# A change to a kernel

A Trainium2 kernel in raw Bass. Each change is traced through the code before it is run; then its result is given, and at the end why.

## The inputs

From the reference program:

~~~python
D_MODEL = 2048
BATCH = 1
SEQ = 256
DEPTH = 1
SSM_EXPAND = 2
SSM_D_INNER = SSM_EXPAND * D_MODEL
SSM_HEAD_DIM = 64
SSM_HEADS = SSM_D_INNER // SSM_HEAD_DIM
SSM_GROUPS = 8
SSM_HEADS_PER_GROUP = SSM_HEADS // SSM_GROUPS
SSM_STATE = 128
SSM_CONV = 4
SSM_CHUNK = 256
SSM_CONV_CH = SSM_D_INNER + 2 * SSM_GROUPS * SSM_STATE
ATT_HEAD_DIM = 64
ATT_HEADS = D_MODEL // (2 * ATT_HEAD_DIM)
ATT_QK = 2 * ATT_HEADS * ATT_HEAD_DIM
ATT_V = ATT_HEADS * 2 * ATT_HEAD_DIM
Q_BLOCK = 128
ROPE_THETA = 10000.0
FFN_HIDDEN = (((8 * D_MODEL + 2) // 3 + 255) // 256) * 256
IN_SIZES = (SSM_D_INNER, SSM_CONV_CH, SSM_HEADS, ATT_QK, ATT_QK, ATT_V, D_MODEL, D_MODEL)
IN_TOTAL = sum(IN_SIZES)
NORM_EPS = 1e-6
SUBLN_EPS = 1e-5
kernel_name = "hybrid_gated_ssd_diffattn_swiglu"
_drawn_inputs = setup_inputs
def setup_inputs(seed: int = 0) -> dict:
    key = jax.random.key(seed)
    ks = jax.random.split(key, 24)
    f32 = jnp.float32
    L = DEPTH
    def normal(k, shape, scale):
        return jax.random.normal(k, shape, f32) * scale
    dt0 = jnp.exp(jax.random.uniform(ks[5], (L, SSM_HEADS), f32, math.log(1e-3), math.log(1e-1)))
    return {
        'x': normal(ks[0], (BATCH, SEQ, D_MODEL), 1.0),
        'mix_norm_w': 1.0 + normal(ks[1], (L, D_MODEL), 0.02),
        'w_in': normal(ks[2], (L, D_MODEL, IN_TOTAL), D_MODEL ** -0.5),
        'conv_w': normal(ks[3], (L, SSM_CONV, SSM_CONV_CH), SSM_CONV ** -0.5),
        'conv_b': normal(ks[4], (L, SSM_CONV_CH), 0.02),
        'dt_bias': dt0 + jnp.log(-jnp.expm1(-dt0)),
        'a_log': jnp.log(jax.random.uniform(ks[6], (L, SSM_HEADS), f32, 1.0, 16.0)),
        'd_skip': 1.0 + normal(ks[7], (L, SSM_HEADS), 0.02),
        'ssm_norm_w': 1.0 + normal(ks[8], (L, SSM_D_INNER), 0.02),
        'w_ssm_proj': normal(ks[9], (L, SSM_D_INNER, D_MODEL), SSM_D_INNER ** -0.5),
        'q_norm_w': 1.0 + normal(ks[10], (L, ATT_HEAD_DIM), 0.02),
        'k_norm_w': 1.0 + normal(ks[11], (L, ATT_HEAD_DIM), 0.02),
        'lambda_q1': normal(ks[12], (L, ATT_HEAD_DIM), 0.1),
        'lambda_k1': normal(ks[13], (L, ATT_HEAD_DIM), 0.1),
        'lambda_q2': normal(ks[14], (L, ATT_HEAD_DIM), 0.1),
        'lambda_k2': normal(ks[15], (L, ATT_HEAD_DIM), 0.1),
        'subln_w': 1.0 + normal(ks[16], (L, 2 * ATT_HEAD_DIM), 0.02),
        'w_attn_proj': normal(ks[17], (L, ATT_V, D_MODEL), ATT_V ** -0.5),
        'w_out': normal(ks[18], (L, D_MODEL, D_MODEL), D_MODEL ** -0.5),
        'ffn_norm_w': 1.0 + normal(ks[19], (L, D_MODEL), 0.02),
        'w_ffn_gate': normal(ks[20], (L, D_MODEL, FFN_HIDDEN), D_MODEL ** -0.5),
        'w_ffn_up': normal(ks[21], (L, D_MODEL, FFN_HIDDEN), D_MODEL ** -0.5),
        'w_ffn_down': normal(ks[22], (L, FFN_HIDDEN, D_MODEL), FFN_HIDDEN ** -0.5),
    }
def setup_inputs(seed=0):
    import zlib
    import numpy as np
    out = dict(_drawn_inputs(seed))
    spreads = {}
    factors = {'conv_b': 4.219,
     'd_skip': 8.0,
     'ssm_norm_w': 5.824,
     'q_norm_w': 6.723,
     'k_norm_w': 7.165,
     'lambda_q2': 8.0,
     'subln_w': 7.018,
     'ffn_norm_w': 4.587}
    for name, (base, spread) in spreads.items():
        noise = np.random.default_rng([zlib.crc32(name.encode()), seed]).standard_normal(out[name].shape)
        drawn = base * np.exp(spread * noise) if base else spread * noise
        out[name] = __import__('jax').numpy.asarray(drawn.astype(out[name].dtype))
    for name, factor in factors.items():
        out[name] = (out[name] * factor).astype(out[name].dtype)
    return out
~~~

## The kernel

This version passes the check below. Parts that the changes do not touch are left out, as marked.

~~~python
from contextlib import ExitStack, contextmanager
import concourse.bass as bass
import numpy as np
from concourse import mybir
F32 = mybir.dt.float32
F32R = mybir.dt.float32r
BF16 = mybir.dt.bfloat16
ALU = mybir.AluOpType
ACT = mybir.ActivationFunctionType
AX = mybir.AxisListType.X
P = 128
T = 256
TT = T // P
D = 2048
KD = D // P
DI = 2 * D
KI = DI // P
HS = 64
HP = 64
G = 8
HG = HS // G
NS = 128
TAPS = 4
XBC = DI + 2 * G * NS
NA = 16
DH = 64
STARTED = 2
FF = 5632
KF = FF // P
CW = 512
CT = CW // P
UK = 2
RING = 4
LEAD = 4
UPC = KD // UK
WARM_START, WARM_TILE, WARM_UNIT = 8, 4, 3
H_STEPS = ((4, 5), (6,), (7,), (), (), (), (), ())
H_UNITS = ((2, 3), (4, 5), (6,), (7,), (), (), (), ())
X_PIECES = ((0, 1), (1, 2), (2, 4), (4, 6), (6, 8))
SETS = KD // (2 * UK)
SEVEN = 2
RAWS = 4 * SETS
PRODUCTS = ("P1", "P2", "P3", "P5", "P7", "P6", "P4")
FIRST7 = 4 * SEVEN
AFTER7 = FIRST7 + len(PRODUCTS)
# ... lines 46 to 51 stand in the diff
COL_DT = COL_X + XBC
COL_Q = COL_DT + HS
COL_K = COL_Q + D
COL_V = COL_K + D
COL_GS = COL_V + D
COL_GA = COL_GS + D
NORM_EPS = 1e-6
SUBLN_EPS = 1e-5
LAM_INIT = 0.8 - 0.6 * float(np.exp(-0.3 * 0))
MASKED = -1e30
MAX, SUM, INVERSE, RATIO, SQUARES, SCRATCH, RSTD, ATT_COLUMNS = 0, 4, 8, 12, 14, 16, 18, 32
C_ID, C_TRI, C_MASK_SL, C_MASK_QK, C_ROPE = 0, P, 2 * P, 3 * P, 4 * P
C_ALL = C_ROPE + TT * 2 * DH
R_CONV = 2 * (XBC // P)
R_MIX, R_BIAS = 0, KD
R_FFN, R_SSM = R_BIAS + XBC // P, R_BIAS + XBC // P + KD
R_SUB = R_SSM + KI
R_ALL = R_SUB + 1
def constants():
    c = np.zeros((P, C_ALL), np.float32)
    c[:, C_ID:C_ID + P] = np.eye(P, dtype=np.float32)
    row, col = np.arange(P)[:, None], np.arange(P)[None, :]
    c[:, C_TRI:C_TRI + P] = (row <= col)
    c[:, C_MASK_SL:C_MASK_SL + P] = np.where(row <= col, 0.0, MASKED)
    c[:, C_MASK_QK:C_MASK_QK + P] = np.where(col <= row, 0.0, -MASKED)
    half = DH // 2
    inv = np.float32(10000.0) ** (-np.arange(half, dtype=np.float32) / np.float32(half))
# ... lines 79 to 85 left out
class Tally:
    def __init__(self):
        self.base, self.n, self.slot = 0, 0, 0
    def step(self, k=1):
        self.n += k
        self.slot += k
        return self.base + self.n
    def now(self, k=0):
        return self.base + self.n + k
@contextmanager
def repeat(engine, times, counts):
    before = [t.n for t, _ in counts]
    with engine.Fori(0, times) as i:
        for (t, per), n in zip(counts, before):
            t.base, t.n = i * per + n, 0
# ... lines 101 to 103 left out
    for (t, per), n in zip(counts, before):
        t.base, t.n = 0, n + times * per
def layer(nc, x, mix_norm_w, w_in, conv_w, conv_b, dt_bias, a_log, d_skip, ssm_norm_w, w_ssm_proj,
          q_norm_w, k_norm_w, lambda_q1, lambda_k1, lambda_q2, lambda_k2, subln_w, w_attn_proj,
          w_out, ffn_norm_w, w_ffn_gate, w_ffn_up, w_ffn_down, consts, out):
    ctx = ExitStack()
    with ctx:
        base = -(-nc.sbuf_base // 64) * 64
        def at(name, kb, shape, dtype=F32):
            return nc.alloc_sbuf_tensor_at(name, shape, dtype, offset=base + int(kb * 1024))
        def sem(name):
            return ctx.enter_context(nc.semaphore(name))
        w_raw = at("w_raw", 0, [P, RING, UK, CW])
        w_hi = at("w_hi", 16, [P, RING, UK, CW], F32R)
        w_lo = at("w_lo", 32, [P, RING, UK, CW], F32R)
# ... lines 119 to 144 left out
        v_all = at("v_all", 119, [P, TT, D])
        bc_row = at("bc_row", 135, [P, TT, 2 * G * NS])
        bc = at("bc", 119, [P, 2 * G, T])
        merge_a = at("merge_a", 151, [P, D // CW, TT, CW])
# ... lines 149 to 162 left out
        x_row = at("x_row", 119, [P, TT, D])
# ... lines 164 to 174 left out
        after = at("after", 201, [P, P])
# ... lines 176 to 186 left out
        gate_s = at("gate_s", 167, [P, D // CW, TT, CW])
# ... lines 188 to 190 left out
        x2 = at("x2", 183, [P, TT, D])
# ... lines 192 to 195 left out
        x2_sq = at("x2_sq", 87, [P, TT, D])
# ... lines 197 to 204 left out
        raw_in = [sem(f"raw_in{r}") for r in range(RING)]
        hi_ready = sem("hi_ready")
        lo_ready = sem("lo_ready")
        mm_done = sem("mm_done")
# ... lines 209 to 233 left out
        acs_masked, decay_exp, decay_ready = sem("acs_masked"), sem("decay_exp"), sem("decay_ready")
        after_ready, edge_ready, xdt_end_ready, late_ready = (sem(n) for n in ("after_ready", "edge_ready", "xdt_end_ready", "late_ready"))
        bT_ready, cb_sum, cb_ready = sem("bT_ready"), sem("cb_sum"), sem("cb_ready")
        xs_ready, xs_T, xdt_ready, xrow_ready, skip_ready = (sem(n) for n in (
            "xs_ready", "xs_T", "xdt_ready", "xrow_ready", "skip_ready"))
        z_ready, y_sum, y_gated, y_squared, y_rstd, y_ready, y_T, yT_ready = (sem(n) for n in (
            "z_ready", "y_sum", "y_gated", "y_squared", "y_rstd", "y_ready", "y_T", "yT_ready"))
        y_hi_ready, y_lo_ready, y_added = sem("y_hi_ready"), sem("y_lo_ready"), sem("y_added")
        m_ready, m_T, m_hi_ready, m_lo_ready = sem("m_ready"), sem("m_T"), sem("m_hi_ready"), sem("m_lo_ready")
        x2_in, x2_ready, x2_T, x2_hi_ready, x2_lo_ready = (sem(n) for n in (
            "x2_in", "x2_ready", "x2_T", "x2_hi_ready", "x2_lo_ready"))
        x2_ss, x2_rstd = sem("x2_ss"), sem("x2_rstd")
        s_summed, s_hi_ready, s_lo_ready = sem("s_summed"), sem("s_hi_ready"), sem("s_lo_ready")
        weights_summed, p1_ready, mids_free, gates_summed = (sem(n) for n in ("weights_summed", "p1_ready", "mids_free", "gates_summed"))
        gate_f_ready, a_ready, a_T, a_hi_ready, a_lo_ready = (sem(n) for n in (
            "gate_f_ready", "a_ready", "a_T", "a_hi_ready", "a_lo_ready"))
        early_rows, out_done_act = sem("early_rows"), sem("out_done_act")
        out_ready, out_done = sem("out_ready"), [sem(f"out_done{p}") for p in range(2)]
        block = ctx.enter_context(nc.Block())
        conv_rows = conv_w[0].rearrange("j (m p) -> (j m) p", p=P)
        @block.sync
        def _(sp):
            unit = Tally()
            def load(source, row_tile, col):
                r = unit.slot % RING
                if not (unit.n < RING and isinstance(unit.base, int)):
                    sp.wait_ge(lo_ready, unit.now(1 - RING))
# ... lines 261 to 266 stand in the diff
            def columns(n):
                first, last = X_PIECES[n]
                cut = slice(first * UK * P, last * UK * P)
                sp.dma_start(x_row[:, :, cut], x[0, :, cut].rearrange("(t p) d -> p t d", p=P)).then_inc(x_in[n], 16)
            def other_vectors(u):
                if u < 7:
                    n = (0, 1, 2, 5, 6, 7, 8)[u]
                    vector = (dt_bias, a_log, d_skip, None, None, lambda_q1, lambda_k1, lambda_q2, lambda_k2)[n]
                    sp.dma_start(bcast[:, n], vector[0].partition_broadcast(P)).then_inc(bcast_in, 16)
                else:
                    sp.dma_start(mask_in[:], consts[:, C_MASK_QK:C_MASK_QK + P]).then_inc(tables_in, 16)
                if u < 2:
                    sp.dma_start(rows[0:R_CONV, u], conv_rows[u * R_CONV:(u + 1) * R_CONV, :]).then_inc(rows_in, 16)
                elif u < 6:
                    first, last, vector = ((R_BIAS, R_FFN, conv_b), (R_FFN, R_SSM, ffn_norm_w),
                                           (R_SSM, R_SUB, ssm_norm_w), (R_SUB, R_ALL, subln_w))[u - 2]
                    sp.dma_start(rows[first:last, 2], vector[0].rearrange("(m p) -> m p", p=P)).then_inc(rows_in, 16)
                elif u == 6:
                    sp.dma_start(cst[:], consts[:, C_TRI:C_TRI + 2 * P]).then_inc(const_in, 16)
            for c in range(4):
                for u in range(UPC):
                    if c == 0 and u <= RING:
                        columns(u)
                    load(w_in, u * UK, COL_Q + c * CW)
                    if c == 1:
                        other_vectors(u)
            for first, pairs in ((COL_K, 2), (COL_V, 2)):
                with repeat(sp, pairs, [(unit, 2 * UPC)]) as i:
                    for c in range(2):
                        chunk(w_in, i * (2 * CW) + first + c * CW)
            sp.wait_ge(qk_ready, 2 * D // CW)
            sp.dma_start(wdt[:], w_in[0, :, COL_DT:COL_DT + HS].rearrange("(k p) n -> p k n", p=P)).then_inc(wdt_in, 16)
            for n, first in enumerate((COL_BC, COL_GA)):
                with repeat(sp, 2, [(unit, 2 * UPC)]) as i:
                    for c in range(2):
                        for u in range(UPC):
                            if u in (4, 5):
                                a = u - 4
                                head = 8 * n + 2 * c + a
                                sp.wait_ge(qk_T, i * 4 + max(head - 1, 0) + STARTED)
                                src = qk[:, :, bass.ds(i * 4 + head, 1)].rearrange("p w o t d -> p w (o t) d")
                                sp.dma_start(qk_row[:, a], src).then_inc(row_in[a], 16)
                            load(w_in, u * UK, i * (2 * CW) + first + c * CW)
            with repeat(sp, 2, [(unit, 2 * UPC)]) as i:
                for c in range(2):
                    chunk(w_attn_proj, i * (2 * CW) + c * CW)
            with repeat(sp, G, [(unit, 2 * UPC)]) as i:
                chunk(w_in, i * CW + COL_X)
                chunk(w_in, (i + i) * (CW // 2) + COL_Z)
            with repeat(sp, 2, [(unit, 2 * UPC)]) as i:
                for c in range(2):
                    chunk(w_in, i * (2 * CW) + COL_GS + c * CW)
            sp.wait_ge(y_T, G)
            sp.dma_start(x2[:], x[0].rearrange("(t p) d -> p t d", p=P)).then_inc(x2_in, 16)
            with repeat(sp, 2, [(unit, 4 * UPC)]) as i:
                for c in range(2):
                    chunk(w_ssm_proj, i * (2 * CW) + c * CW, 2 * UPC)
            with repeat(sp, 2, [(unit, 2 * UPC)]) as i:
                for c in range(2):
                    chunk(w_out, i * (2 * CW) + c * CW)
            with repeat(sp, FF // CW, [(unit, OPERANDS)]) as i:
                for s in range(SETS):
                    first, second = 2 * UK * s, 2 * UK * s + UK
                    if s == SEVEN:
                        for source, row in ((w_ffn_gate, first), (w_ffn_up, first), (w_ffn_up, second), (w_ffn_gate, second)):
# ... lines 332 to 346 stand in the diff
            sp.wait_ge(out_ready, TT * c + 1)
            sp.dma_start(out[0, 0:P, c * CW:(c + 1) * CW], out_row[:, c % 2, 0]).then_inc(out_done[c % 2], 16)
            sp.wait_ge(out_ready, TT * c + 3)
            sp.dma_start(out[0, P:T, c * CW + CW // 2:(c + 1) * CW], out_row[:, c % 2, 1, CW // 2:CW]).then_inc(out_done[c % 2], 16)
            for p in range(2):
                sp.wait_ge(out_done[p], 16 * TT * D // CW // 2)
        @block.scalar
        def _(act):
            unit = Tally()
            nc.scalar.dma_start(rows[R_MIX:R_BIAS, 2], mix_norm_w[0].rearrange("(m p) -> m p", p=P)).then_inc(mix_in, 16)
            for n, vector in ((3, q_norm_w), (4, k_norm_w)):
                nc.scalar.dma_start(bcast[:, n], vector[0].partition_broadcast(P)).then_inc(norms_in, 16)
            nc.scalar.dma_start(rope_in[:], consts[:, C_ROPE:].rearrange("p (t w d) -> p t w d", t=TT, w=2)).then_inc(norms_in, 16)
            for stage in (qk_T, scores, prob_ready, wts_ready, wts_T, pv, o_sums, o_T, ya_lo_ready):
# ... lines 361 to 371 stand in the diff
                act.wait_ge(mm_done, unit.now(-LEAD))
            def sums(p):
                return acc[p][:].rearrange("p b (n t) -> p (b n) t", t=T)
            act.wait_ge(mix_T, 1)
            nc.scalar.activation(cols[:, R_MIX:R_BIAS], acc[1][:, 1, 0:KD], ACT.Copy).then_inc(mix_ready, 1)
            act.wait_ge(mix_ready, 1)
            def h_rounded(b):
                act.wait_ge(side_T, b + 1)
                for k in (2 * b, 2 * b + 1):
                    last = nc.scalar.activation(h_hi[:, k], side[:, b % 4, (k % 2) * T:(k % 2 + 1) * T], ACT.Copy,
                                                scale=cols[:, R_MIX + k:R_MIX + k + 1])
                last.then_inc(side_hi, 1)
            for b in range(LEAD):
                h_rounded(b)
                split_hi()
            def chunk_squares(c, first=False, second=False):
                for u in range(UPC):
                    if first:
                        for b in H_STEPS[u]:
                            h_rounded(b)
                    split_hi()
                    if first and u in (4, 5):
                        t = u - 4
                        for n in range(len(X_PIECES)):
                            act.wait_ge(x_in[n], 16)
                        nc.scalar.activation(qk[:, 0, 8 * t:8 * t + 8], x_row[:, t].rearrange("p (a b c) -> p a b c", a=8, b=2),
                                             ACT.Square, accum_out=x_ss[:, t:t + 1]).then_inc(ss_ready, 1)
                    if second and u == 5:
# ... lines 400 to 403 left out
                    if second and u == 6:
# ... lines 405 to 409 left out
                if first:
# ... lines 411 to 414 left out
            chunk_squares(0, first=True)
            chunk_squares(1, second=True)
# ... lines 417 to 419 left out
            with repeat(act, 2, [(unit, 2 * UPC)]) as i:
                for c in range(2):
                    for u in range(UPC):
                        split_hi()
                    chunk_done()
                    for t in range(TT):
                        last = nc.scalar.activation(v_all[:, t, bass.ds(i * (2 * CW) + c * CW, CW)], acc[c][:, t], ACT.Copy,
# ... lines 427 to 431 left out
            def conv_first_taps(source, tile, buf, n):
                return nc.scalar.activation(buf, source, ACT.Identity, bias=cols[:, bass.ds(tile + (R_BIAS + n), 1)],
                                            scale=taps[:, TAPS - 1, bass.ds(tile + n, 1)])
# ... lines 435 to 451 left out
            def output_hi(h):
                act.wait_ge(o_T, h + 1 + STARTED)
                nc.scalar.activation(ya_hi[:, bass.ds(h, 1)].rearrange("p o t -> p (o t)"), side[:, 0, 0:T], ACT.Copy,
                                     scale=subln_scale).then_inc(ya_hi_ready, 1)
            def chunk_with_heads(a):
                for u in range(UPC):
                    split_hi()
# ... lines 459 to 470 left out
            with repeat(act, 2, [(unit, 2 * UPC)]) as i:
                for c in range(2):
                    chunk_with_heads(i * 4 + 2 * c)
                    for t in range(TT):
                        last = nc.scalar.activation(bc_row[:, t, bass.ds(i * (2 * CW) + c * CW, CW)], acc[c][:, t], ACT.Copy,
# ... lines 476 to 485 left out
            for c in range(4):
                for u in range(UPC):
                    split_hi()
# ... lines 489 to 509 left out
            def x_chunk(g, head):
                for u in range(UPC):
                    split_hi()
                    if head and u < 2 * G // CT:
# ... lines 514 to 520 left out
                    if u == 6:
                        if head:
                            act.wait_ge(bc_ready, 2 * G // CT)
                        else:
                            act.wait_ge(cb_sum, g)
                        nc.scalar.activation(bT[:], bc[:, bass.ds(g, 1)].rearrange("p o t -> p (o t)"), ACT.Copy).then_inc(bT_ready, 1)
# ... lines 527 to 530 left out
            def exps(g, hf, head):
# ... lines 532 to 534 left out
                for h4 in range(HG // 2):
                    h = hf * (HG // 2) + h4
                    for t in range(TT):
                        last = nc.scalar.activation(decay[:, h, t], acs_b[:, hf, h4, t * P:(t + 1) * P], ACT.Exp,
                                                    bias=neg_acs[:, t, bass.ds(g * HG + h, 1)])
                last.then_inc(decay_exp, 1)
            def z_chunk(g, head):
                for u in range(UPC):
                    split_hi()
# ... lines 544 to 568 left out
            with repeat(act, G - 1, [(unit, 2 * UPC)]) as i:
                x_chunk(i + 1, False)
                z_chunk(i + 1, False)
            for c in range(4):
                for u in range(UPC):
                    split_hi()
                    if c == 0 and u == 4:
                        tail_squares(G - 1)
                    if c >= 1 and u in (1, 3, 5):
                        n = 3 * (c - 1) + (u - 1) // 2
                        if n < KI // 4:
                            act.wait_ge(yT_ready, G)
                            nc.scalar.activation(y_hi[:, 4 * n:4 * n + 4], yT[:, 4 * n:4 * n + 4], ACT.Copy).then_inc(y_hi_ready, 1)
                chunk_done()
                for t in range(TT):
                    last = nc.scalar.activation(gate_s[:, c, t], acc[c % 2][:, t], ACT.Sigmoid, scale=x_rstd[:, t:t + 1])
                last.then_inc(acc_free[c % 2], 1)
            def merged_hi(c):
                act.wait_ge(m_T, c + 1)
                nc.scalar.activation(m_hi[:, c * CT:(c + 1) * CT], side[:, 2:4].rearrange("p b (n t) -> p (b n) t", t=T),
                                     ACT.Copy).then_inc(m_hi_ready, 1)
            for c in range(4):
                for u in range(2 * UPC):
                    split_hi()
                    if c and u == 3:
                        merged_hi(c - 1)
            def residual_hi(c):
                act.wait_ge(x2_T, c + 1)
                for n in range(CT):
                    k = c * CT + n
                    last = nc.scalar.activation(x2T_hi[:, k], side[:, 2:4].rearrange("p b (n t) -> p (b n) t", t=T)[:, n],
                                                ACT.Copy, scale=cols[:, R_FFN + k:R_FFN + k + 1])
# ... lines 601 to 607 stand in the diff
                        residual_hi(c - 1)
            def product_hi(i):
                act.wait_ge(a_T, i + 1)
                nc.scalar.activation(a_hi[:, bass.ds(i * CT, CT)], side[:, 0:2].rearrange("p b (n t) -> p (b n) t", t=T),
                                     ACT.Copy).then_inc(a_hi_ready, 1)
            def operand_hi(i, at):
                if at == OPERANDS:
                    unit.slot = 0
                if FIRST7 <= at < AFTER7:
# ... lines 617 to 629 stand in the diff
                unit.step()
            def ffn_pair(i, head):
                for at in range(OPERANDS):
                    operand_hi(i, at + LEAD)
                    if head and at == 1:
                        act.wait_ge(s_summed, 1)
                        nc.scalar.activation(s_hi[:], s_sum[:], ACT.Copy).then_inc(s_hi_ready, 1)
                    if head and at == 2:
                        residual_hi(3)
                    if head and at in (3, 4):
                        t = at - 3
                        nc.scalar.activation(x2_sq[:, t], x2[:, t], ACT.Square, accum_out=x2_sums[:, t:t + 1]).then_inc(x2_ss, 1)
                    if not head and at == 3:
                        product_hi(i - 1)
                    if at == FIRST7 + 1:
                        act.wait_ge(mm_done, unit.now(-LEAD - 1))
                        if not head:
                            act.wait_ge(a_ready, i)
                        nc.scalar.activation(gate_f[:, 0], side[:, 2], ACT.Copy).then_inc(p1_ready, 1)
                    if at == AFTER7 + 1:
                        if head:
                            act.wait_ge(x2_rstd, 1)
                        act.wait_ge(gates_summed, i + 1)
                        nc.scalar.activation(gate_f[:, 0], gate_f[:, 0], ACT.Silu, scale=x2_scale[:, 0:1])
                        nc.scalar.activation(up_f[:, 1], up_f[:, 1], ACT.Silu, scale=x2_scale[:, 1:2]).then_inc(gate_f_ready, 1)
                raw.step(RAWS)
            raw = Tally()
            raw.n = unit.n - LEAD
            ffn_pair(0, True)
# ... lines 659 to 665 stand in the diff
            act.wait_ge(out_ready, TT * c + 2)
            nc.scalar.dma_start(out[0, P:T, c * CW:c * CW + CW // 2], out_row[:, c % 2, 1, 0:CW // 2]).then_inc(out_done_act, 16)
            act.wait_ge(out_done_act, 16)
        @block.vector
        def _(dve):
            unit, own = Tally(), Tally()
            def link(instruction):
                instruction.then_inc(dve_step, 1)
                dve.wait_ge(dve_step, own.step())
            def split_lo():
                r = unit.slot % RING
                dve.wait_ge(hi_ready, unit.now(1))
                nc.vector.tensor_tensor(w_lo[:, r], w_raw[:, r], w_hi[:, r].bitcast(F32), ALU.subtract).then_inc(lo_ready, 1)
                unit.step()
            def chunk_done():
                dve.wait_ge(mm_done, unit.now(-LEAD))
            def sums(p):
                return acc[p][:].rearrange("p b (n t) -> p (b n) t", t=T)
            nc.vector.memset(ones[:], 1.0).then_inc(ones_ready, 1)
            dve.wait_ge(mix_ready, 1)
            def h_remainder(b):
                dve.wait_ge(side_hi, b + 1)
                for k in (2 * b, 2 * b + 1):
                    last = nc.vector.scalar_tensor_tensor(
                        out=h_lo[:, k], in0=side[:, b % 4, (k % 2) * T:(k % 2 + 1) * T], scalar=cols[:, R_MIX + k:R_MIX + k + 1],
                        in1=h_hi[:, k].bitcast(F32), op0=ALU.mult, op1=ALU.subtract)
                last.then_inc(side_lo, 1)
            for b in range(LEAD):
                h_remainder(b)
                split_lo()
            def rope_tables():
                dve.wait_ge(norms_in, 3 * 16)
                for w in range(2):
# ... lines 699 to 701 left out
                    for t in range(TT):
                        nc.vector.scalar_tensor_tensor(out=rope[:, w, t, 0], in0=rope_in[:, t, 0], scalar=scale, in1=norm_w,
                                                       op0=ALU.mult, op1=ALU.mult)
                        for first, other in ((0, half), (half, 0)):
                            last = nc.vector.scalar_tensor_tensor(
                                out=rope[:, w, t, 1, first:first + half], in0=rope_in[:, t, 1, first:first + half], scalar=scale,
# ... lines 708 to 729 left out
            def qk_chunk(which, i, c, head=False, second=False):
                for u in range(UPC):
# ... lines 732 to 735 left out
                    if head and u == LEAD:
                        rope_tables()
                    if second and u == LEAD:
                        mask_and_vectors()
                    if second and u == UPC - 1:
# ... lines 741 to 755 left out
                for t in range(TT):
                    src = rot_a[:, t].rearrange("p (n s d) -> p n s d", s=2, d=DH)
                    dst = qk[:, which, bass.ds(i * 8 + c * 4, 4), t].rearrange("p n (s d) -> p n s d", d=DH)
                    rstd = qk_rstd[:, 8 * t:8 * t + 8].rearrange("p (n s) -> p n s", s=2).unsqueeze(3)
                    last = nc.vector.tensor_tensor(dst, src, rstd.broadcast_to([P, 4, 2, DH]), ALU.mult)
                last.then_inc(qk_ready, 1)
            for i in range(2):
                for c in range(2):
                    qk_chunk(0, i, c, head=i == c == 0, second=i == 0 and c == 1)
# ... lines 765 to 773 left out
            def conv_other_taps(source, tile, buf, n, back):
                return nc.vector.scalar_tensor_tensor(
                    out=buf[:, back:T], in0=source[:, 0:T - back], scalar=taps[:, TAPS - 1 - back, bass.ds(tile + n, 1)],
# ... lines 777 to 821 left out
            def output_lo(h):
                dve.wait_ge(ya_hi_ready, h + 1)
                nc.vector.scalar_tensor_tensor(
                    out=ya_lo[:, bass.ds(h, 1)].rearrange("p o t -> p (o t)"), in0=side[:, 0, 0:T], scalar=subln_scale,
                    in1=ya_hi[:, bass.ds(h, 1)].rearrange("p o t -> p (o t)").bitcast(F32),
# ... lines 827 to 904 left out
            def tail_gated(g):
                dve.wait_ge(y_sum, g + 1)
                by_head = "p (h d) -> p h d"
                nc.vector.tensor_tensor(
                    xdt_end[:].rearrange(by_head, d=HP), side[:, 2].rearrange(by_head, d=HP),
                    edge[:, 1, bass.ds(g * HG, HG)].unsqueeze(2).broadcast_to([P, HG, HP]), ALU.mult)
# ... lines 911 to 922 left out
            def tail_transposed(g):
                dve.wait_ge(y_T, g + 1)
                nc.vector.tensor_tensor(yT[:, bass.ds(g * CT, CT)], side[:, 2:4].rearrange("p b (n t) -> p (b n) t", t=T),
                                        cols[:, bass.ds(g * CT + R_SSM, CT)].unsqueeze(2).broadcast_to([P, CT, T]),
# ... lines 927 to 949 left out
            def z_chunk(g, head):
                by_head = "p (h d) -> p h d"
                for u in range(UPC):
# ... lines 953 to 966 left out
                    if u == 5:
                        dve.wait_ge(xs_T, g + 1)
                        for t in range(TT):
                            last = nc.vector.tensor_tensor(
                                xdt[:, t].rearrange(by_head, d=HP), side[:, 2 + t].rearrange(by_head, d=HP),
                                dt[:, t, bass.ds(g * HG, HG)].unsqueeze(2).broadcast_to([P, HG, HP]), ALU.mult)
# ... lines 973 to 976 left out
                        nc.vector.tensor_tensor(
                            xdt_end[:].rearrange(by_head, d=HP), xdt[:, 0].rearrange(by_head, d=HP),
                            edge[:, 0, bass.ds(g * HG, HG)].unsqueeze(2).broadcast_to([P, HG, HP]), ALU.mult).then_inc(xdt_end_ready, 1)
            x_chunk(0, True)
            z_chunk(0, True)
            with repeat(dve, G - 1, [(unit, 2 * UPC), (own, conv_links)]) as i:
                x_chunk(i + 1, False)
                z_chunk(i + 1, False)
            for c in range(4):
                for u in range(UPC):
                    split_lo()
                    if c == 0 and u == 3:
                        tail_gated(G - 1)
                    if c == 0 and u == 6:
                        tail_normed(G - 1)
                    if c == 1 and u == 1:
                        tail_transposed(G - 1)
# ... lines 994 to 1023 left out
            for c in range(D // CW):
# ... lines 1025 to 1035 left out
            def product_lo(i):
                dve.wait_ge(a_hi_ready, i + 1)
                cut = bass.ds(i * CT, CT)
# ... lines 1039 to 1045 left out
                nc.vector.tensor_tensor(s_sum[:, S3], a11, a21, ALU.subtract)
                link(nc.vector.tensor_tensor(s_sum[:, S1], a21, a22, ALU.subtract))
                link(nc.vector.tensor_tensor(s_sum[:, S2], a11, s_sum[:, S1], ALU.subtract))
                nc.vector.tensor_tensor(s_sum[:, S4], a12, s_sum[:, S2], ALU.subtract).then_inc(s_summed, 1)
            def operand_lo(at):
                if at == OPERANDS:
                    unit.slot = 0
                if FIRST7 <= at < AFTER7:
                    source = RAW_SLOT[at - FIRST7]
                else:
                    source = (at if at < FIRST7 else at - (OPERANDS - RAWS)) % RING
                r = unit.slot % RING
                dve.wait_ge(hi_ready, unit.now(1))
                nc.vector.tensor_tensor(w_lo[:, r], w_raw[:, source], w_hi[:, r].bitcast(F32), ALU.subtract).then_inc(lo_ready, 1)
                unit.step()
            def weights_sum(at, one, other):
                return nc.vector.tensor_tensor(w_raw[:, at], w_raw[:, one], w_raw[:, other], ALU.add).then_inc(weights_summed, 1)
            def ffn_pair(i, head):
                for at in range(OPERANDS):
                    operand_lo(at + LEAD)
                    if head and at == 0:
                        stationary_sums()
                    if head and at == 2:
                        dve.wait_ge(s_hi_ready, 1)
                        nc.vector.tensor_tensor(s_lo[:], s_sum[:], s_hi[:].bitcast(F32), ALU.subtract).then_inc(s_lo_ready, 1)
                    if head and at == 3:
                        residual_lo(D // CW - 1)
# ... lines 1073 to 1079 stand in the diff
                        dve.wait_ge(weights_summed, i * 4 + 2)
                        weights_sum(2, 0, 2)
                    if at == FIRST7 - LEAD + 3:
                        dve.wait_ge(weights_summed, i * 4 + 3)
                        weights_sum(3, 2, 3)
                    if at == AFTER7 - 2:
                        dve.wait_ge(mm_done, unit.now(-LEAD))
                        dve.wait_ge(p1_ready, i + 1)
                        if not head:
                            dve.wait_ge(a_T, i)
                        link(nc.vector.tensor_tensor(up_f[:, 0], side[:, 1], gate_f[:, 0], ALU.subtract))
                        link(nc.vector.tensor_tensor(up_f[:, 1], up_f[:, 0], side[:, 3], ALU.subtract))
                    if at == AFTER7 - 1:
                        nc.vector.tensor_tensor(up_f[:, 0], side[:, 0], up_f[:, 0], ALU.add)
                        nc.vector.tensor_tensor(gate_f[:, 1], side[:, 0], up_f[:, 1], ALU.add).then_inc(mids_free, 1)
                    if at == AFTER7:
                        dve.wait_ge(mm_done, unit.now(1 - LEAD))
                        nc.vector.tensor_tensor(gate_f[:, 0], acc[0][:, 0], gate_f[:, 0], ALU.add)
                        nc.vector.tensor_tensor(up_f[:, 1], acc[0][:, 1], up_f[:, 1], ALU.subtract).then_inc(gates_summed, 1)
                        dve.wait_ge(gates_summed, i + 1)
                        nc.vector.sem_inc(acc_free[0], 1)
                    if at == OPERANDS - 2:
                        dve.wait_ge(mm_done, unit.now(1 - LEAD))
                        dve.wait_ge(mids_free, i + 1)
                        nc.vector.tensor_tensor(up_f[:, 0], acc[1][:, 0], up_f[:, 0], ALU.add)
                        link(nc.vector.tensor_tensor(gate_f[:, 1], acc[1][:, 1], gate_f[:, 1], ALU.add))
                        nc.vector.sem_inc(acc_free[1], 1)
# ... lines 1107 to 1113 left out
                raw.step(RAWS)
            raw = Tally()
            raw.n = unit.n - LEAD
            ffn_pair(0, True)
            with repeat(dve, FF // CW - 1, [(unit, OPERANDS), (raw, RAWS), (own, 3)]) as i:
                ffn_pair(i + 1, False)
            for c in range(D // CW):
                final = c == D // CW - 1
                for u in range(KF // UK - (LEAD if final else 0)):
                    split_lo()
                    if c == 0 and u == 3:
                        product_lo(FF // CW - 1)
                if final:
                    dve.wait_ge(out_done[c % 2], 16 * TT)
                    dve.wait_ge(early_rows, 1)
                    for first, last in ((0, 0), (0, CW // 2), (CW // 2, CW)):
                        t = 1 if last else 0
                        if last == CW // 2:
                            dve.wait_ge(mm_done, unit.now(0))
                        part = slice(first, last if t else CW)
                        nc.vector.tensor_tensor(out_row[:, c % 2, t, part], acc[c % 2][:, t, part],
                                                x2[:, t, c * CW + first:c * CW + (last if t else CW)], ALU.add).then_inc(out_ready, 1)
                    continue
                dve.wait_ge(mm_done, unit.now(-LEAD))
# ... lines 1138 to 1145 left out
        def _(pool):
            own = Tally()
            def rsqrt(out, mean_of, sums_at, tmp, eps):
                n = sums_at.shape[1]
                nc.gpsimd.tensor_tensor(tmp, sums_at, constant[1 / mean_of][:, 0:n], ALU.mult).then_inc(pool_step, 1)
                pool.wait_ge(pool_step, own.step())
                nc.gpsimd.tensor_tensor(tmp, tmp, constant[eps][:, 0:n], ALU.add).then_inc(pool_step, 1)
                pool.wait_ge(pool_step, own.step())
                return nc.gpsimd.tensor_tensor(out, tmp, power[:, 0:n], ALU.pow)
            pool.wait_ge(ones_ready, 1)
            nc.gpsimd.affine_select(ident, ones[:], [[-1, P]], ALU.is_equal, 0.0, base=0, channel_multiplier=1).then_inc(ident_ready, 1)
            constant = {}
            for n, value in enumerate((1 / D, 1 / DH, 1 / (2 * DH), 1 / CW, NORM_EPS, SUBLN_EPS)):
# ... lines 1159 to 1161 left out
            pool.wait_ge(pool_step, own.step())
            for t in range(TT):
                pool.wait_ge(ss_ready, t + 1)
                rsqrt(x_rstd[:, t:t + 1], D, x_ss[:, t:t + 1], x_scratch[:, t:t + 1], NORM_EPS).then_inc(rstd_ready, 1)
            pool.wait_ge(rstd_ready, TT)
            with repeat(pool, 2 * D // CW, [(own, 3)]) as i:
                pool.wait_ge(ss_ready, i + (TT + 1))
                rsqrt(qk_scratch, DH, qk_ss, qk_scratch, NORM_EPS).then_inc(pool_step, 1)
                pool.wait_ge(pool_step, own.step())
# ... lines 1171 to 1182 left out
            def loads(g):
                for hf in range(2):
                    heads = acs_dram[bass.ds(g * HG + hf * 4, 4), :]
                    pool.dma_start(acs_b[:, hf], heads.partition_broadcast(P)).then_inc(acs_in[hf], 16)
            def group(g):
# ... lines 1188 to 1194 left out
                for t in range(TT):
                    x_heads = y_row[:, t].rearrange(by_head, d=HP)
                    last = nc.gpsimd.tensor_tensor(
                        x_heads, x_heads, d_skip_b[:, bass.ds(g * HG, HG)].unsqueeze(2).broadcast_to([P, HG, HP]), ALU.mult)
# ... lines 1199 to 1205 left out
            with repeat(pool, G - 1, [(own, 2)]) as i:
# ... lines 1207 to 1210 left out
            tail(G - 1)
            pool.wait_ge(x2_ss, TT)
            rsqrt(x2_scale, D, x2_sums, x2_scratch, NORM_EPS).then_inc(x2_rstd, 1)
        @block.tensor
        def _(pe):
            unit, pair = Tally(), Tally()
            def rows_unit(p, k0, stat_hi, stat_lo, first, last):
                r = unit.slot % RING
                pe.wait_ge(lo_ready, unit.step())
                for kk in range(UK):
                    for t in range(TT):
                        cut = slice(t * P, (t + 1) * P)
                        for n, (a, w) in enumerate(((stat_hi, w_hi), (stat_hi, w_lo), (stat_lo, w_hi))):
                            done = nc.tensor.matmul(acc[p][:, t], a[:, k0 + kk, cut], w[:, r, kk], start=first and kk == n == 0,
                                                    stop=last and kk == UK - 1 and n == 2)
                done.then_inc(mm_done, 1)
            def chunk(p, hi, lo, units=UPC, between=None):
                pe.wait_ge(acc_free[p], pair.now(1))
# ... lines 1229 to 1232 left out
                if p:
                    pair.step()
# ... lines 1235 to 1255 left out
            def h_transposed(b):
                n = next(n for n, (first, last) in enumerate(X_PIECES) if first <= b < last)
# ... lines 1258 to 1287 left out
            def head_scores(h):
                pe.wait_ge(qkT_ready, h + 1)
                pe.wait_ge(prob_ready, h + STARTED)
                for q in range(TT):
                    first, width = q * P, (q + 1) * P
                    for m in range(2):
                        half = slice(m * DH, (m + 1) * DH)
                        last = nc.tensor.matmul(side[:, 1 + m, first:first + width], qkT[half, 0, q * P:(q + 1) * P],
# ... lines 1296 to 1302 left out
            def head_values(h):
                pe.wait_ge(wtsT_ready, h + 1)
                pe.wait_ge(o_sums, h + STARTED)
                v0, v1 = (v_all[:, t, bass.ds(h * P, P)] for t in range(TT))
# ... lines 1307 to 1369 left out
            def to_columns(tile, first):
                for n in range(CT):
                    for t in range(TT):
                        at_col = (n % 2) * T + t * P
                        last = transpose(side[:, 2 + n // 2, at_col:at_col + P], tile[:, t, first + n * P:first + (n + 1) * P])
# ... lines 1375 to 1419 left out
            def z_between(g, first=False):
                def between(u):
                    if u == 0:
# ... lines 1423 to 1429 left out
                        if first:
# ... lines 1431 to 1433 left out
                        c_rows = bc[:, bass.ds(g + G, 1)].rearrange("p o t -> p (o t)")
                        c_late = bc[:, bass.ds(g + G, 1), P:T].rearrange("p o t -> p (o t)")
                        nc.tensor.matmul(side[:, 0, 0:T], bT[:, 0:P], c_rows, start=True, stop=True)
                        nc.tensor.matmul(side[:, 0, T:T + P], bT[:, P:T], c_late, start=True, stop=True).then_inc(cb_sum, 1)
                        if not first:
                            y_columns(g - 1)
                    if u == 4:
                        pe.wait_ge(xs_ready, g + 1)
                        if not first:
# ... lines 1443 to 1450 left out
            with repeat(pe, G - 1, [(unit, 2 * UPC), (pair, 1)]) as i:
                chunk(0, h_hi, h_lo, between=tail_between(i))
                chunk(1, h_hi, h_lo, between=z_between(i + 1))
            def last_columns(u):
                if u == 0:
                    y_columns(G - 1)
            for c, between in enumerate((tail_between(G - 1), last_columns, None, None)):
                chunk(c % 2, h_hi, h_lo, between=between)
            def merged_columns(c):
# ... lines 1460 to 1462 left out
                else:
                    pe.wait_ge(yT_ready, G)
# ... lines 1465 to 1471 left out
            for c in range(D // CW):
# ... lines 1473 to 1490 left out
            for c in range(D // CW):
# ... lines 1492 to 1500 left out
            def one_product(out_at, hi_of, lo_of, first, last):
                r = unit.slot % RING
                pe.wait_ge(lo_ready, unit.step())
                for kk in range(UK):
                    for n, (a, w) in enumerate(((hi_of(kk), w_hi), (hi_of(kk), w_lo), (lo_of(kk), w_hi))):
                        done = nc.tensor.matmul(out_at, a, w[:, r, kk], start=first and kk == n == 0, stop=last and kk == UK - 1 and n == 2)
                done.then_inc(mm_done, 1)
# ... lines 1508 to 1521 left out
            def ffn_pair(i, head):
                unit.slot = 0
                for s in range(SETS):
# ... lines 1525 to 1532 left out
                    for p in range(2):
                        if s == 0:
                            pe.wait_ge(acc_free[p], pair.now(1))
# ... lines 1536 to 1541 left out
                pair.step()
            pe.wait_ge(x2_lo_ready, 3)
            ffn_pair(0, True)
            with repeat(pe, FF // CW - 1, [(unit, OPERANDS), (pair, 1)]) as i:
                ffn_pair(i + 1, False)
            unit.slot = 0
            def last_ffn(u):
                if u == 2:
                    products_columns(FF // CW - 1)
                if u == KF // UK - 3:
                    pe.wait_ge(a_lo_ready, FF // CW)
            def final_unit(p, k0, stat_hi, stat_lo):
                r = unit.slot % RING
                pe.wait_ge(lo_ready, unit.step())
# ... lines 1556 to 1562 left out
                done.then_inc(mm_done, 1)
            pe.wait_ge(a_lo_ready, FF // CW - 1)
# ... lines 1565 to 1567 left out
            pe.wait_ge(acc_free[1], pair.now(1))
# ... lines 1569 to 1571 left out
            pair.step()
def kernel(**inputs):
# ... lines 1574 to 1576 left out
    names = ("x", "mix_norm_w", "w_in", "conv_w", "conv_b", "dt_bias", "a_log", "d_skip", "ssm_norm_w", "w_ssm_proj",
             "q_norm_w", "k_norm_w", "lambda_q1", "lambda_k1", "lambda_q2", "lambda_k2", "subln_w", "w_attn_proj",
             "w_out", "ffn_norm_w", "w_ffn_gate", "w_ffn_up", "w_ffn_down")
# ... lines 1580 to 1582 left out
    out = nc.dram_tensor("out", (1, T, D), F32, kind="ExternalOutput").ap()
# ... lines 1584 to 1586 left out
~~~

## The check

Each version is built for the chip and then run in the instruction-level simulator with its race detector on. The run must end, and the outputs must be finite and agree with the reference within bounds. A version can fail by a data race, a semaphore race, a deadlock, NaN or inf, wrong values, a read of memory that it has not written, or a refusal by the build. The simulator fills memory that was never written with NaN and refuses most reads of bytes that still belong to an earlier tile.

## Change 1, to the kernel above

~~~diff
--- before.py
+++ after.py
@@ -46,6 +46,7 @@
 OPERANDS = RAWS + len(PRODUCTS) - 4
 RAW_SLOT = (0, 3, 2, 0, 1, 2, 3)
 S1, S2, S3, S4 = 0, 1, 2, 3
+PLAIN_UNITS = UPC * (7 * D // CW + 2 * G) + 3 * UPC * D // CW
 COL_Z = 0
 COL_X = DI
 COL_BC = COL_X + DI
@@ -261,6 +262,13 @@
                 src = source[0, row_tile * P:(row_tile + UK) * P, bass.ds(col, CW)]
                 sp.dma_start(w_raw[:, r], src.rearrange("(k p) n -> p k n", p=P)).then_inc(raw_in[r], 16)
                 unit.step()
+            def load_two(source, row_tile, col):
+                r = unit.slot % RING
+                sp.wait_ge(lo_ready, unit.now(2 - RING))
+                src = source[0, row_tile * P:(row_tile + 2 * UK) * P, bass.ds(col, CW)]
+                both = w_raw[:, r:r + 2].rearrange("p r k n -> p (r k) n")
+                sp.dma_start(both, src.rearrange("(k p) n -> p k n", p=P)).then_inc(raw_in[r], 16)
+                unit.step(2)
             def chunk(source, col, units=UPC):
                 for u in range(units):
                     load(source, u * UK, col)
@@ -332,15 +340,18 @@
                             load(source, row, i * CW)
                         unit.n += OPERANDS - RAWS
                     else:
-                        for source, row in ((w_ffn_gate, first), (w_ffn_gate, second), (w_ffn_up, first), (w_ffn_up, second)):
-                            load(source, row, i * CW)
+                        for source in (w_ffn_gate, w_ffn_up):
+                            load_two(source, first, i * CW)
             def store(c):
                 for t in range(TT):
                     sp.wait_ge(out_ready, TT * c + t + 1)
                     sp.dma_start(out[0, t * P:(t + 1) * P, c * CW:(c + 1) * CW], out_row[:, c % 2, t]).then_inc(out_done[c % 2], 16)
             for c in range(D // CW):
                 for u in range(KF // UK):
-                    load(w_ffn_down, u * UK, c * CW)
+                    if c or u >= RING:
+                        load(w_ffn_down, u * UK, c * CW)
+                    elif u % 2 == 0:
+                        load_two(w_ffn_down, u * UK, c * CW)
                     if c and u == KF // UK // 2:
                         store(c - 1)
             c = D // CW - 1
@@ -361,11 +372,11 @@
                 nc.scalar.sem_inc(stage, STARTED)
             nc.scalar.sem_inc(acc_free[0], 1)
             nc.scalar.sem_inc(acc_free[1], 1)
-            def split_hi(extra=0, held=RING):
+            def split_hi(extra=0, shared=0, two=False):
                 s, r = unit.n - extra, unit.slot % RING
-                act.wait_ge(raw_in[r], unit.base * (16 // RING) + 16 * (s // RING + 1))
+                act.wait_ge(raw_in[r - r % 2 if two else r], unit.base * (16 // RING) + 16 * (s // RING + 1) - (shared if r % 2 else 0))
                 if not (isinstance(unit.base, int) and s < RING):
-                    act.wait_ge(mm_done, unit.now(1 - held))
+                    act.wait_ge(mm_done, unit.now(1 - RING))
                 nc.scalar.activation(w_hi[:, r], w_raw[:, r], ACT.Copy).then_inc(hi_ready, 1)
                 unit.step()
             def chunk_done():
@@ -601,7 +612,7 @@
                 last.then_inc(x2_hi_ready, 1)
             for c in range(4):
                 for u in range(UPC):
-                    split_hi()
+                    split_hi(two=c == D // CW - 1 and u >= UPC - LEAD)
                     if c == 0 and u == 2:
                         merged_hi(3)
                     if c and u == 3:
@@ -617,13 +628,16 @@
                     n = at - FIRST7
                     source = RAW_SLOT[n]
                     if n < 3:
-                        act.wait_ge(raw_in[source], raw.now(RAWS // 2) * (16 // RING) + 16)
+                        if source % 2:
+                            act.wait_ge(raw_in[source], i * 16 + (PLAIN_UNITS * (16 // RING) + 16))
+                        else:
+                            act.wait_ge(raw_in[source], raw.now(RAWS // 2) * (16 // RING) + 16)
                     else:
                         act.wait_ge(weights_summed, i * 4 + (n - 2))
                 else:
                     nth = at if at < FIRST7 else at - (OPERANDS - RAWS)
                     source = nth % RING
-                    act.wait_ge(raw_in[source], raw.now(nth - source) * (16 // RING) + 16)
+                    act.wait_ge(raw_in[source - source % 2], raw.now(nth - source) * (16 // RING) + 16)
                 held = RING if at < OPERANDS else (3, 3, 3, 7)[at - OPERANDS]
                 act.wait_ge(mm_done, unit.now(1 - held))
                 nc.scalar.activation(w_hi[:, unit.slot % RING], w_raw[:, source], ACT.Copy).then_inc(hi_ready, 1)
@@ -659,7 +673,7 @@
             with repeat(act, FF // CW - 1, [(unit, OPERANDS), (raw, RAWS)]) as i:
                 ffn_pair(i + 1, False)
             for n in range(4 * (KF // UK) - LEAD):
-                split_hi(unit.n - LEAD - n - raw.n)
+                split_hi(unit.n - LEAD - n - raw.n, 16 * (3 * FF // CW + 1))
                 if n == 2:
                     product_hi(FF // CW - 1)
             c = D // CW - 1
@@ -1073,7 +1087,7 @@
                     if not head and at == 3:
                         product_lo(i - 1)
                     if at == FIRST7 - LEAD:
-                        dve.wait_ge(raw_in[1], raw.now(RAWS // 2) * (16 // RING) + 16)
+                        dve.wait_ge(raw_in[1], i * 16 + (PLAIN_UNITS * (16 // RING) + 16))
                         weights_sum(0, 0, 1)
                     if at == FIRST7 - LEAD + 2:
                         weights_sum(1, 1, 2)
~~~

### Trace

1. The hunks, in order.
- `PLAIN_UNITS`: a new integer used in wait targets.
- `load_two`: one DMA into two adjacent `w_raw` slots, waiting on `lo_ready` and incrementing only `raw_in[r]`.
- FFN loader: sets other than `SEVEN` use `load_two` for gate and up. The first four `w_ffn_down` units use it too.
- `split_hi`: `held` goes; `shared` and `two` change which `raw_in` is awaited and with what value.
- `w_out` loop on ACT: `two=` for the last four splits.
- `operand_hi`: new `raw_in` index and targets.
- Down splits: `shared` is passed.
- DVE: a new target for `raw_in[1]` before `weights_sum(0, 0, 1)`.

2. Constants. UPC = 8, SETS = 4, RAWS = 16, FIRST7 = 8, AFTER7 = 15, OPERANDS = 19, FF // CW = 11. `PLAIN_UNITS` = 8*(28+16) + 96 = 448. The SP stream before the FFN, in eight-unit chunks, is Q 4, K 4, V 4, BC 4, GA 4, attn 4, x and z 16, GS 4, ssm 8 (double length), w_out 4. That is 56 chunks, or 448 units. Each slot gets 112 loads, so every `raw_in` stands at 1792. The constant agrees.

3. Does `load_two` place the same bytes? Source rows `row_tile*P` to `(row_tile+4)*P` split into k = 0..3. The destination `p r k n -> p (r k) n` merges contiguous dims to [128, 4, 512]. k = 0, 1 fill slot r and k = 2, 3 fill slot r+1. Previously slot r+1 held row `second = first + 2`, the same tiles. The order gate, gate, up, up is kept. Partitions remain in dim 0, as the Trainium skill's SBUF page requires of an access pattern, and the last dim is contiguous. The slot is always 0 or 2: the SP slot count at the FFN is a multiple of 4, and each body adds 16. So `r:r+2` stays inside RING.

4. Is the slot pair free when `load_two` writes? A single load of unit n waits for `lo_ready` >= n-3. The pair waits for n-2, which is the requirement of unit n+1.
- First pair, n = 448: waits for 446, so units 444 and 445 are finished. Those are slots 0 and 1.
- Within an iteration, n = 2: waits for base+0, so the previous operands 17 and 18 (slots 2, 3) are finished.
- Set 1, n = 4: waits for 2, covering operands 0 and 1. n = 6 waits for 4, covering 2 and 3.
- Set 3, after `unit.n += OPERANDS - RAWS`, n = 15: waits for 13, so operands 0..12 are finished. `RAW_SLOT` is (0,3,2,0,1,2,3), so slot 0 is last read as an operand by 11 and slot 1 by 12.
- n = 17: waits for 15, so operand 14 (slot 3) and operand 13 (slot 2) are finished.
- Next iteration, n = 19: waits for 17, covering operands 15 and 16.

5. Could a `weights_sum` still be reading slot 0 or 1 at that point? The sums stand at trips 4, 6, 6 and 7 of DVE's loop, and `operand_lo(12)` at trip 8. The last reader of slot 0 is `weights_sum(2, 0, 2)`, and DVE waits for `weights_summed` `i * 4 + 3` before the fourth sum, hence before operand 12. Slot 1 is read and written by the second sum, waited for by `i * 4 + 2`. The fourth sum touches slots 2 and 3; operand 14's hi waits for `weights_summed` at `i*4+4`, and the slot 2 and 3 load waits for that operand's lo. Ordered.

6. Counts per FFN iteration. `raw_in[0]` and `raw_in[2]` get three pair loads and one single load, 64 each. `raw_in[1]` and `raw_in[3]` get only the `SEVEN` load, 16 each. On ACT, four splits run ahead, so `unit.n` = 452 and `raw.n` = 448 at the start.

7. Do the first four FFN operands wait correctly? They are the w_out splits at c = 3, u = 4..7, with s = 448..451 and r = 0..3. `raw_in[r - r % 2]` is 0, 0, 2, 2, with target 16*(112+1) = 1808. Each pair load raises its semaphore from 1792 to 1808. These splits are in an unrolled loop, so `base` is 0. Closed by `two=c == D // CW - 1 and u >= UPC - LEAD`.

8. `operand_hi`, i = 0.
- at 4..7: nth - source = 4, target (448+4)*4+16 = 1824 on semaphores 0, 0, 2, 2. The second pair load gives 1824.
- at 8: source 0, raw.now(8) gives 1840, the third increment. at 10: source 2, likewise.
- at 9: source 3, target 1808; one increment after 1792.
- at 15..18: nth 12..15, target 1856, the fourth increment.
- at 19..22: nth 16..19, target 1872, the next iteration's first pair.

A middle trip, i = 5: `raw_in[3]` target is 80+1808 = 1888, and the actual value is 1792+6*16 = 1888. At i = 10, at 19..22 want 1792+704+16 = 2512. The stream then carries `w_ffn_down`, whose units 0..3 come as pairs at u = 0 and 2, giving 2512 on semaphores 0 and 2. That is why those units must be paired, and they are.

9. DVE's wait before `weights_sum(0, 0, 1)`: `raw_in[1]` at i*16+1808, the `SEVEN` load of iteration i. At i = 10 the target is 1968 = 1792+176. Does anything ACT no longer awaits leave slot 1 uncovered? Pair data in slot 1 is covered by `raw_in[0]`, and the `SEVEN` data is read raw only by DVE. Slot 0 is covered through `hi_ready` of operand 8, and slot 2 through operand 10.

10. Down phase. `raw.n` = 448+176 = 624, so s = 628+n. At n = 0, r = 0, since `unit.slot` was reset at at = 19 and stepped four times. The target is 16*158 = 2528; the actual is 2496+16+16 = 2528. At r = 1 the target is 2528-544 = 1984, with shared = 16*(33+1) = 544. Actual `raw_in[1]` is 1968 after the FFN, nothing from the pair, and u = 5 makes 1984. r = 2 and 3 match the same way. The last, n = 83, has s = 711, r = 3: 16*178-544 = 2304. Actual: 1968 plus (88-4)/4 = 21 loads of 16, which is 2304.

11. Could two DMAs on one semaphore overlap, the hazard the Trainium skill's DMA page warns of? The next increment of `raw_in[0]` belongs to a load that waits for `lo_ready` of the slot's old operand, whose hi waited for the earlier DMA. For `raw_in[1]` the next `SEVEN` or u = 5 load waits for a later `lo_ready`, after DVE's own wait. Each is ordered, and the target is exactly the full count.

12. Could the later pair wait deadlock? The load for operands 15 and 16 needs lo of operand 12, at trip 8 on both engines. ACT first needs that load at trip 11. The load for 17 needs lo of 14 (trip 10) and is needed at trip 13. The down pair needs lo of 16 (trip 12) and is needed at trip 15. At the w_out boundary, unit 448 needs lo of 445, already issued earlier. PE consumes in the same order. No cycle appears in the printed lines.

13. `held` is dropped from `split_hi`, whose default was RING, and the printed calls never pass it; `operand_hi` keeps its own. Other lines are left out and are not guessed at.

14. Weighing. Every slot reuse, semaphore target and byte placement agrees at the first, middle and last trips. The riskiest access is the pair load into slots 0 and 1 after the seven products, closed by `sp.wait_ge(lo_ready, unit.now(2 - RING))` = base+13. The down-phase offset 544 also agrees. The forecast is a pass.

Verdict before the run: it passes the check (chance of passing: 94 in 100).

### Result

The version passed the check. It also gave the right result on a Trainium2 chip.

## Why change 1 passed

A near version deadlocked:

~~~text
DeadlockException: Deadlock detected!
simulate(): machine quiescent with 36 timeline(s) still parked — deadlock:
  core 0 I-10766: parked on SemWait { wait: SyncWait { sync_type: semaphore, id: 105, ant_name: Some("lo_ready"), wait_mode: sem_ge_imm, wait_value: Some(450), wait_reg: None }, receive_overhead_ns: 29 }
  core 0 I-12596: parked on SemWait { wait: SyncWait { sync_type: semaphore, id: 105, ant_name: Some("lo_ready"), wait_mode: sem_ge_reg, wait_value: None, wait_reg: Some("SP_tmp_1697") }, receive_overhead_ns: 0 }
[cut]
~~~

From that version to this one:

~~~diff
--- before.py
+++ after.py
@@ -373,7 +373,7 @@
             nc.scalar.sem_inc(acc_free[0], 1)
             nc.scalar.sem_inc(acc_free[1], 1)
-            def split_hi(extra=0, shared=0):
+            def split_hi(extra=0, shared=0, two=False):
                 s, r = unit.n - extra, unit.slot % RING
-                act.wait_ge(raw_in[r], unit.base * (16 // RING) + 16 * (s // RING + 1) - (shared if r % 2 else 0))
+                act.wait_ge(raw_in[r - r % 2 if two else r], unit.base * (16 // RING) + 16 * (s // RING + 1) - (shared if r % 2 else 0))
                 if not (isinstance(unit.base, int) and s < RING):
                     act.wait_ge(mm_done, unit.now(1 - RING))
@@ -613,5 +613,5 @@
             for c in range(4):
                 for u in range(UPC):
-                    split_hi()
+                    split_hi(two=c == D // CW - 1 and u >= UPC - LEAD)
                     if c == 0 and u == 2:
                         merged_hi(3)
~~~

The easiest place to break is the last four splits of the `w_out` loop, which run LEAD = 4 ahead and so take FFN units 448 to 451. `load_two` fills slots r and r+1 but increments only `raw_in[r]`, with r = 0 or 2. When unit 449 (slot 1) arrives, `raw_in[1]` still stands at 1792, while its split wants 16*(449//4+1) = 1808. `raw_in[r - r % 2 if two else r]`, with `two=c == D // CW - 1 and u >= UPC - LEAD`, moves that wait to `raw_in[0]`, which the pair load brings to 1808.

The near version lacked both lines. Unit 448 could be split, giving `lo_ready` 449; the split of unit 449 parked on `raw_in[1]`. The next increment of `raw_in[1]` is the `SEVEN` load, and SP must first issue the pair at n = 452, which waits for `lo_ready` 450. The message shows an immediate wait for 450, likely PE's for unit 449, and a register wait with the prefix SP, likely that pair load inside `repeat`. ACT's own wait is not in the uncut lines. The deciding rule comes from the code: a `raw_in` wait for a slot's load must name the semaphore that this load increments.

The trace in hindsight. The forecast was right. Step 7 decided it: it names the four look-ahead splits and the wait that moves to the even semaphore. Step 5 is false in one place: "The last reader of slot 0 is `weights_sum(2, 0, 2)`". That sum runs at trip 6; operand 11, with `RAW_SLOT[3]` = 0, reads slot 0 at trip 7, as step 4 has it. The reuse still closes, since the pair load at n = 15 waits for `lo_ready` base+13. The targets 1808, 1824, 1872, 2512, 2528, 1984 and 2304 recount correctly. Step 13 left open other lines that are not printed; the pass settles them for the simulator.

To carry over. When one DMA replaces two and increments only one of two per-slot semaphores, recount every wait on the other, including look-ahead splits that sit in the preceding phase's loop and already consume the new loads.
